# A change to a kernel

A Trainium2 kernel in Tile. Each change is traced through the code before it is run; then its result is given, and at the end why.

## The inputs

From the reference program:

~~~python
D_MODEL = 1024
BATCH = 1
SEQ = 128
DEPTH = 1
DEC_BATCH = 1
DEC_SEQ = 1024
PAST_LEN = 128
GRID_W = 64
HEAD_DIM = 64
N_HEADS_A = 8
N_KV_A = 2
N_HEADS_B = 8
N_KV_B = 2
WIDTH_A = N_HEADS_A * HEAD_DIM
WIDTH_B = N_HEADS_B * HEAD_DIM
MIX_WIDTH = WIDTH_A + WIDTH_B
KV_W_A = N_KV_A * HEAD_DIM
KV_W_B = N_KV_B * HEAD_DIM
SPLIT_SIZES = (WIDTH_A, KV_W_A, KV_W_A, WIDTH_A, WIDTH_B, KV_W_B, KV_W_B, WIDTH_B)
SPLIT_IDX = tuple(int(v) for v in np.cumsum(SPLIT_SIZES)[:-1])
IN_WIDTH = int(sum(SPLIT_SIZES))
Q_BLOCK = 128
WINDOW = 128
ROPE_THETA = 10000.0
EPS = 1e-6
NEG_INF = -1e30
kernel_name = "hybrid_parallel_gqa_window_diffusion_step"
_drawn_inputs = setup_inputs
def setup_inputs(seed: int = 0) -> dict:
    key = jax.random.key(seed)
    ks = jax.random.split(key, 20)
    f32 = jnp.float32
    nrm = lambda k, shape, s: jax.random.normal(k, shape, f32) * s
    return {
        "x_prompt": nrm(ks[0], (BATCH, SEQ, D_MODEL), 1.0),
        "x_sample": nrm(ks[1], (DEC_BATCH, DEC_SEQ, D_MODEL), 1.0),
        "cache_k_a": nrm(ks[2], (DEC_BATCH, DEPTH, PAST_LEN, N_KV_A, HEAD_DIM), 1.0),
        "cache_v_a": nrm(ks[3], (DEC_BATCH, DEPTH, PAST_LEN, N_KV_A, HEAD_DIM), 1.0),
        "cache_k_b": nrm(ks[4], (DEC_BATCH, DEPTH, PAST_LEN, N_KV_B, HEAD_DIM), 1.0),
        "cache_v_b": nrm(ks[5], (DEC_BATCH, DEPTH, PAST_LEN, N_KV_B, HEAD_DIM), 1.0),
        "c": nrm(ks[6], (DEC_BATCH, D_MODEL), 1.0),
        "c_ctx": nrm(ks[7], (D_MODEL,), 1.0),
        "w_mod": nrm(ks[8], (DEPTH, D_MODEL, 3 * D_MODEL), 0.02),
        "b_mod": nrm(ks[9], (DEPTH, 3 * D_MODEL), 0.02),
        "norm_gain": 1.0 + nrm(ks[10], (DEPTH, D_MODEL), 0.02),
        "w_in": nrm(ks[11], (DEPTH, D_MODEL, IN_WIDTH), D_MODEL ** -0.5),
        "qn_a": 1.0 + nrm(ks[12], (DEPTH, HEAD_DIM), 0.02),
        "kn_a": 1.0 + nrm(ks[13], (DEPTH, HEAD_DIM), 0.02),
        "qn_b": 1.0 + nrm(ks[14], (DEPTH, HEAD_DIM), 0.02),
        "kn_b": 1.0 + nrm(ks[15], (DEPTH, HEAD_DIM), 0.02),
        "sink_b": nrm(ks[16], (DEPTH, N_HEADS_B), 0.5),
        "w_out": nrm(ks[17], (DEPTH, MIX_WIDTH, D_MODEL), MIX_WIDTH ** -0.5),
    }
def setup_inputs(seed=0):
    import zlib
    import numpy as np
    out = dict(_drawn_inputs(seed))
    spreads = {}
    factors = {'cache_k_a': 8.0,
     'cache_v_a': 8.0,
     'cache_k_b': 7.668,
     'cache_v_b': 6.31,
     'norm_gain': 3.059,
     'qn_a': 8.0,
     'kn_a': 2.791,
     'qn_b': 8.0,
     'kn_b': 3.039,
     'sink_b': 8.0}
    for name, (base, spread) in spreads.items():
        noise = np.random.default_rng([zlib.crc32(name.encode()), seed]).standard_normal(out[name].shape)
        drawn = base * np.exp(spread * noise) if base else spread * noise
        out[name] = __import__('jax').numpy.asarray(drawn.astype(out[name].dtype))
    for name, factor in factors.items():
        out[name] = (out[name] * factor).astype(out[name].dtype)
    return out
~~~

## The kernel

This version passes the check below. Parts that the changes do not touch are left out, as marked.

~~~python
from contextlib import ExitStack
import numpy as np
import concourse.bass as bass
import concourse.tile as tile
from concourse import mybir
from concourse._compat import with_exitstack
F32 = mybir.dt.float32
F32R = mybir.dt.float32r
BF16 = mybir.dt.bfloat16
AF = mybir.ActivationFunctionType
ALU = mybir.AluOpType
AX = mybir.AxisListType
PSUM = bass.MemoryType.PSUM
DRAM = bass.MemoryType.DRAM
P = 128
D = 1024
KT = D // P
HD = 64
NT = 9
TOK = NT * P
NL = 8
GRID_W = 64
THETA = 10000.0
EPS = 1e-6
NEG = -1e30
CQ = {0: 0, 1: 1280}
CG = {0: 768, 1: 2048}
CKV = {0: 512, 1: 1792}
WRAW = 3
PROMPT_AT = 32
KS = (0, 1, 4, 5, 2, 3, 6, 7)
PL_DVE = (1, 2, 3)
SUMS_AT = (1, 2, 4)
LAG = 3
LEAD = 4
EARLY = (0, 2)
LOADED = 4
NAT_AT = (0, 1, 2, 3)
NAT_FIRST = (0, 1, 2, 3)
MX_AT = (-4, -3, -2, -2, -1, 4, 5, 5, 7, 7, 8, 8)
MX_FIRST = (0, 1, 2, 2, 3, 4, 4, 5, 6, 6, 7, 8)
PH_DVE = 0
MX_END = 10
SPLIT_LAG = 2
WO_LATE = {12: 8, 13: 9, 11: 21, 14: 22, 15: 23}
WO_STEPS = ((0, 4, 4), (1, 5, 5), (2, 6), (3, 7), (4, 8, 6), (5, 9), (6, 11), (7, 12, 10), (8, 13), (9, 14), (10, 16))
TURN = 2
PUT_LOW = 2
QUERY_AT = (0, 2, 3, 6)
PAD = 2
SECOND_FROM = 5
WARM = (8, 4)
LOADLEAD = 5
OUTRATE = 2.5
PADRATE = 3
ADDED = (4, 9)
POOL_LO = ("gb",)
NOG = 5
PES = 3
GATE_LATE = 2
END_AT = (1, 4, 6, 9)
PROMPT_END = (2, 4, 5, 7)
QTS = 5
PROMPT_LEAD = 4
EX_AT = (2, 2, 5)
ROWS_AT = (1, 1, 4, 6)
KV_ORDER = [0] + list(range(1, NT))
GATE_AT = (3, 7)
QUERY_LAST = (0, 1, 2, 4)
CACHE_AT = 8
VC_AT = 6
ONES_AT = 14
KEY_AT = (1, 3, 4)
KEY_TURN = 3
KEYS = 3
AHEAD = 3
THIRDS = [(0, 512), (512, 768), (768, TOK)]
GROUP = (1, 2, 4)
def place(t):
    return (t - 1) % NT
def in_order(tc, engines=None):
    last = {}
    for ins in tc.nc.cur_bb.bb.instructions:
        e = ins.engine
        if engines is not None and e not in engines:
            continue
        if e in last:
            tc.add_manual_dep(ins, last[e].name,
                              mybir.DependencyInfo(mybir.DependencyClass.NoSync, mybir.DependencyReason.DATA),
                              reason="in_order")
        last[e] = ins
@with_exitstack
def hybrid_step(ctx, tc, x_prompt, x_sample, cache_k_a, cache_v_a, cache_k_b, cache_v_b,
# ... lines 94 to 100 left out
    dram = ctx.enter_context(tc.tile_pool(name="dram", bufs=1, space=DRAM))
    q_dram = [[dram.tile([P, 1024], F32, name=f"qd{t}_{m}") for m in range(2)] for t in range(NT)]
    g_dram = dram.tile([16 * HD, TOK], F32, name="gd")
    gate_row = dram.tile([2, D], F32, name="gate_row")
    r_dram = [dram.tile([4, P], F32, name=f"rd{i}") for i in range(2 * NL)]
    agenda = {}
    now = [0]
    def later(n, f):
        agenda.setdefault(now[0] + n, []).append(f)
    def tick():
        now[0] += 1
        for f in agenda.pop(now[0], ()):
            f()
    ps = ctx.enter_context(tc.tile_pool(name="ps", bufs=1, space=PSUM))
    BANKS = {"A": 2, "B": 2, "C": 2, "D": 1, "E": 1}
    turn = {"mm": 0, "tr": 0}
    mm_tags = ["BAAB"]
    def bank(tag, name):
        return ps.tile([P, 512], F32, tag=tag, name=name, bufs=BANKS[tag])
    def bank_mm(name):
        turn["mm"] += 1
        return bank(mm_tags[0][turn["mm"] % len(mm_tags[0])], name)
    def bank_tr(name):
        turn["tr"] += 1
        return bank("DE"[turn["tr"] % 2], name)
    cst = ctx.enter_context(tc.tile_pool(name="cst", bufs=1))
    ident_r = cst.tile([P, P], F32R, name="ident_r")
    ident_b = cst.tile([P, P], BF16, name="ident_b")
    few = ctx.enter_context(tc.tile_pool(name="few", bufs=1, side="right"))
    sink = few.tile([P, 8], F32, name="sink")
    nsink = few.tile([P, 8], F32, name="nsink")
    mhalf = few.tile([P, 8], F32, name="mhalf")
    nc.vector.memset(mhalf, -0.5)
    m_nat = [few.tile([P, 4], F32R, name=f"m_nat{i}") for i in range(2)]
    diag = few.tile([4, 4], F32, name="diag")
    few.tile([P, 8], F32, name="pad0")
    def rsqrt_mean(pool, ss, n, width, name):
        ms = pool.tile([P, width], F32, tag="ms", name=f"ms_{name}")
        nc.vector.tensor_scalar(ms, ss, 1.0 / n, EPS, op0=ALU.mult, op1=ALU.add)
        r = pool.tile([P, width], F32, tag="rs", name=f"rs_{name}")
        nc.gpsimd.tensor_tensor(r, ms, mhalf[:, :width], op=ALU.pow)
        return r
    p1 = ExitStack()
    hp = ctx.enter_context(tc.tile_pool(name="hT", bufs=1))
    h_tile = {}
    for i, (a, b) in enumerate(THIRDS):
        for lo in range(2):
            for c in range(0, KT, GROUP[i]):
                h_tile[lo, i, c] = hp.tile([P, GROUP[i], b - a], F32R, tag=f"h{lo}{i}{c}", name=f"h{lo}_{i}_{c}")
    def h_at(lo, i, k, to):
        c = k - k % GROUP[i]
        return h_tile[lo, i, c][:, k - c, to]
    def third(ts):
        for i, (a, b) in enumerate(THIRDS):
            if a <= ts.start and ts.stop <= b:
                return i, slice(ts.start - a, ts.stop - a)
    sm = p1.enter_context(tc.tile_pool(name="sm", bufs=1))
    gain4 = sm.tile([P, 4, HD], F32, name="gain4")
    gsw4 = sm.tile([P, 4, HD], F32, name="gsw4")
    a_mod = sm.tile([P, KT, 2], F32, name="a_mod")
    b_col = sm.tile([P, KT, 2], F32, name="b_col")
    silc = sm.tile([P, 16], F32, name="silc")
    sm.tile([P, 16], F32, name="pad1")
    wrp = p1.enter_context(tc.tile_pool(name="wr", bufs=WRAW))
    wp = p1.enter_context(tc.tile_pool(name="w", bufs=8))
    class Weights:
        def __init__(self, cols, tag):
            self.pools = [(wrp, WRAW)] * KT
            self.cols, self.tag, self.hi, self.lo, self.raw = cols, tag, [], [], []
        def load(self):
            k = len(self.raw)
            if k == KT:
                return
            pool, bufs = self.pools[k]
            raw = pool.tile([P, 512], F32, tag="raw", name=f"raw{self.tag}_{k}", bufs=bufs)
            o = 0
            for c0, n in self.cols:
                nc.sync.dma_start(raw[:, o : o + n], w_in[P * k : P * k + P, c0 : c0 + n])
                o += n
            self.raw.append(raw)
        def load_all(self):
            for _ in range(sum(n for _, n in set(self.pools))):
                self.load()
        def split(self, eng=None):
            k = len(self.hi)
            h = wp.tile([P, 512], F32R, tag="whi", name=f"whi{self.tag}_{k}")
            l = wp.tile([P, 512], F32R, tag="wlo", name=f"wlo{self.tag}_{k}")
            nc.scalar.copy(h, self.raw[k])
            eng = eng or (nc.gpsimd if self.tag in POOL_LO and k % 2 else nc.vector)
            eng.tensor_tensor(l, self.raw[k], h, op=ALU.subtract)
            self.hi.append(h)
            self.lo.append(l)
            self.load()
    W_QA = Weights([(CQ[0], 512)], "qa")
    W_QB = Weights([(CQ[1], 512)], "qb")
    W_GA = Weights([(CG[0], 512)], "ga")
    W_KV = Weights([(CKV[0], 256), (CKV[1], 256)], "kv")
    W_GB = Weights([(CG[1], 512)], "gb")
    def project(out, w, t, k):
        i, tok = third(slice(P * place(t), P * place(t) + P))
        nc.tensor.matmul(out, h_at(0, i, k, tok), w.hi[k], start=(k == 0), stop=False)
        nc.tensor.matmul(out, h_at(0, i, k, tok), w.lo[k], start=False, stop=False)
        nc.tensor.matmul(out, h_at(1, i, k, tok), w.hi[k], start=False, stop=(k == KT - 1))
    def gate_products(out, w, ch, ts, k, first=True, last=True, part=None):
        cs = slice(P * ch, P * ch + P)
        if part != 1:
            gate_high(out, w, cs, ts, k, first)
        if part != 0:
            i, to = third(ts)
            nc.tensor.matmul(out, w.hi[k][:, cs], h_at(1, i, k, to), start=False, stop=(k == KT - 1 and last))
    def gate_high(out, w, cs, ts, k, first):
        i, to = third(ts)
        nc.tensor.matmul(out, w.hi[k][:, cs], h_at(0, i, k, to), start=(k == 0 and first), stop=False)
        nc.tensor.matmul(out, w.lo[k][:, cs], h_at(0, i, k, to), start=False, stop=False)
    beside = [0.0, 0.0, []]
    def block(out, mm, nxt, end):
        for half in range(2):
            tick()
            for k in range(4 * half, 4 * half + 4):
                mm(k)
                if end and k >= SPLIT_LAG:
                    nxt.split()
                beside[0] += beside[1]
                while beside[0] >= 1.0 and beside[2]:
                    beside[0] -= 1.0
                    beside[2].pop(0)()
        if end:
            for k in range(SPLIT_LAG):
                nxt.split()
    sg_tile = []
    def put_gates(pg, m, ch, ts):
        n = ts.stop - ts.start
        sg = sg_tile[-1](f"sg{m}_{ch}_{ts.start}")[:, 0:n]
        nc.scalar.activation(sg, pg, AF.Silu)
        r0 = 512 * m + P * ch
        (nc.scalar, nc.sync)[m].dma_start(g_dram[r0 : r0 + P, ts], sg)
    def put_pair(pg, ch):
        sg = sg_tile[-1](f"sgp{ch}")
        nc.scalar.activation(sg, pg, AF.Silu)
        nc.scalar.dma_start(g_dram[P * ch : P * ch + 2 * P, 512:768].rearrange("(c p) n -> p c n", p=P),
                            sg.rearrange("p (c n) -> p c n", c=2))
    def gates(w, m, nxt, thirds):
        pieces = [(ch, slice(a, b)) for a, b in thirds for ch in range(4)]
        for ch, ts in pieces:
            pg = bank_mm(f"pg{m}_{ch}_{ts.start}")[:, 0 : ts.stop - ts.start]
            block(pg, lambda k: gate_products(pg, w, ch, ts, k), nxt, nxt and (ch, ts) == pieces[-1])
            later(1, lambda pg=pg, ch=ch, ts=ts: put_gates(pg, m, ch, ts))
            yield
    FIRST = [1, 2, 3, 4, 5, 6]
    with tc.tile_pool(name="st", bufs=2, side="right") as st:
        ident = st.tile([P, P], F32, name="ident", bufs=1)
        nc.sync.dma_start(ident, k_ident)
        nc.vector.tensor_copy(ident_r, ident)
        nc.vector.tensor_copy(ident_b, ident)
        nc.gpsimd.tensor_copy(diag, ident[0:4, 0:4])
        colt = st.tile([P, 48], F32, name="colt", bufs=1)
        nc.sync.dma_start(colt, cols)
        st.tile([P, 16], F32, name="pad3", bufs=1)
        wm = []
        def load_wm(j):
            w = st.tile([P, KT, 2, P], F32, tag="wm", name=f"wm{j}", bufs=3)
            for ks in (slice(0, 4), slice(4, 8)) if j == 0 else (slice(0, 8),):
                nc.sync.dma_start(w[:, ks], w_mod_ss[j][:, ks])
            wm.append(w)
        nc.scalar.activation(silc, colt[:, 0:16], AF.Silu)
        bsc1 = st.tile([P, 8], F32, name="bsc1", bufs=1)
        st.tile([P, 24], F32, name="pad4", bufs=1)
        nc.vector.tensor_scalar(bsc1, colt[:, 32:40], 1.0, None, op0=ALU.add)
        sil2 = silc.rearrange("p (c k) -> p k c", c=2)
        sil32 = st.tile([P, KT, 32], F32, name="sil32", bufs=1)
        nc.gpsimd.memset(sil32, 0.0)
        nc.vector.tensor_copy(sil32[:, :, 0:2], sil2)
        mrows, pmod = {}, {}
        def modulate_rows(j):
            pm = pmod[j] = bank_tr(f"pm{j}")
            for k in range(KT):
                a = 32 * (k % 4)
                nc.tensor.matmul(pm[a : a + 32, 0:256], sil32[:, k, :], wm[j][:, k].rearrange("p s n -> p (s n)"),
                                 start=(k < 4), stop=(k >= 4), tile_position=(0, a))
            mrows[j] = st.tile([P, 256], F32, tag="mrows", name=f"mrows{j}")
            (nc.scalar.copy if j > 1 else nc.vector.tensor_copy)(mrows[j], pm[:, 0:256])
        def modulate(j):
            pm = pmod.pop(j)[:, 256:512]
            for s in range(2):
                cs = slice(P * s, P * s + P)
                nc.tensor.transpose(pm[:, cs], mrows[j][:, cs], ident)
            m4 = st.tile([P, 2, 2], F32, tag="m4", name=f"m4_{j}")
            nc.vector.tensor_reduce(m4, pm.rearrange("p (s g c) -> p s c g", s=2, c=32)[:, :, 0:2, :], axis=AX.X,
                                    op=ALU.add)
            nc.vector.tensor_scalar(a_mod[:, j, :], m4[:, 0], bsc1[:, j : j + 1], colt[:, 16 + j : 17 + j],
                                    op0=ALU.add, op1=ALU.mult)
            nc.vector.tensor_scalar(b_col[:, j, :], m4[:, 1], colt[:, 24 + j : 25 + j], None, op0=ALU.add)
        xn, rx, px = {}, {}, {}
        xT = st.tile([P, KT, TOK], F32, name="xT", bufs=1)
        def load_x(t):
            xn[t] = st.tile([P, D], F32, tag="xn", name=f"xn{t}", bufs=4)
            nc.sync.dma_start(xn[t], x_tile[t])
        def squares(t):
            sq = st.tile([P, D], BF16, tag="sq", name=f"sq{t}", bufs=1)
            ss = st.tile([P, 1], F32, tag="ss", name=f"ss{t}")
            nc.scalar.activation(sq, xn[t], AF.Square, accum_out=ss)
            ms = st.tile([P, 1], F32, tag="ms", name=f"msx{t}")
            nc.gpsimd.tensor_scalar(ms, ss, 1.0 / D, EPS, op0=ALU.mult, op1=ALU.add)
            rx[t] = st.tile([P, 1], F32, tag="rs", name=f"rsx{t}", bufs=4)
            nc.gpsimd.tensor_tensor(rx[t], ms, mhalf[:, 0:1], op=ALU.pow)
        def scaled(t):
            nc.vector.tensor_scalar(xn[t], xn[t], rx.pop(t), None, op0=ALU.mult)
        def turned_tile(t, tags, between=None):
            for c in range(2):
                if c and between:
                    between()
                px[t, c] = bank(tags[c], f"px{t}_{c}")
                for i in range(4):
                    k = 4 * c + i
                    nc.tensor.transpose(px[t, c][:, P * i : P * i + P], xn[t][:, P * k : P * k + P], ident)
        def keep(t, c, copy):
            at = slice(P * place(t), P * place(t) + P)
            copy(xT[:, 4 * c : 4 * c + 4, at], px.pop((t, c)).rearrange("p (k n) -> p k n", n=P))
        def modulated(j, t0, n, cond):
            w = P * n
            dst = slice(P * place(t0), P * place(t0) + w)
            i, to = third(dst)
            a, b = (x[:, j, cond : cond + 1] for x in (a_mod, b_col))
            hf = st.tile([P, 512], F32, tag="hf", name=f"hf{j}_{t0}", bufs=3)
            nc.scalar.activation(h_at(0, i, j, to), xT[:, j, dst], AF.Identity, scale=a, bias=b)
            nc.vector.tensor_scalar(hf[:, :w], xT[:, j, dst], a, b, op0=ALU.mult, op1=ALU.add)
            nc.gpsimd.tensor_tensor(h_at(1, i, j, to), hf[:, :w], h_at(0, i, j, to), op=ALU.subtract)
        for t in (1, 2, 3, 4):
            load_x(t)
# ... lines 330 to 339 left out
        def warm(n):
            idle = bank("D", "idle")
            for _ in range(n):
                nc.tensor.matmul(idle, ident_b, ident_b.unsqueeze(1).to_broadcast([P, 4, P]), start=True, stop=True)
        second = [x for k in range(KT) for x in ((k, 7, 2, 0), (k, 0, 1, 1))]
        def first_gates(ch, k, part=None):
            gate_products(big[ch], W_GA, ch, slice(0, 512), k, part=part)
        def next_gates(ch, k):
            o = 256 * (ch % 2)
            gate_products(small[ch // 2][:, o : o + 256], W_GA, ch, slice(512, 768), k, ch % 2 == 0, ch % 2 == 1)
        def more():
            if second:
                modulated(*second.pop(0))
# ... lines 353 to 376 left out
        sg_tile.append(lambda n: st.tile([P, 512], F32, tag="sg", name=n))
        rest = {3: 7, 4: 8, 5: 0}
        for j in range(1, KT + 2):
# ... lines 380 to 433 left out
            if KT - 2 <= j < KT:
                raw = st.tile([P, KT, 2, P], F32, tag="wm", name=f"raw_qa{j}", bufs=3).rearrange(
# ... lines 436 to 460 left out
    def rope_products(pool, qn, nh, tab_c, tab_s, t, name, bufs=2):
        cb = tab_c[:, t - 1, :].unsqueeze(1).to_broadcast([P, nh, HD])
        ra = pool.tile([P, nh, HD], F32, tag="ra", name=f"ra_{name}", bufs=bufs)
        nc.vector.tensor_tensor(ra, qn, cb, op=ALU.mult)
        rb = pool.tile([P, nh, HD], F32, tag="rb", name=f"rb_{name}", bufs=bufs)
        rv = rb.rearrange("p h (b s f) -> p h b s f", s=2, f=16)
        qv = qn.rearrange("p h (b s f) -> p h b s f", s=2, f=16)
        sv = tab_s[:, t - 1, :].rearrange("p (b s f) -> p b s f", s=2, f=16)
        for s in range(2):
            nc.vector.tensor_tensor(rv[:, :, :, s, :], qv[:, :, :, 1 - s, :],
                                    sv[:, :, s, :].unsqueeze(1).to_broadcast([P, nh, 2, 16]), op=ALU.mult)
        return ra, rb
    def rope_tables(pool, which, wait):
        out = []
        for n, src, g in (("tcos", k_cos, gain4), ("tsin", k_sin, gsw4)):
            tab = pool.tile([P, NL, HD], F32, name=f"{n}{which}", bufs=1)
            nc.sync.dma_start(tab, src)
            later(wait, lambda tab=tab, g=g: nc.vector.tensor_tensor(
                tab, tab, g[:, which, :].unsqueeze(1).to_broadcast([P, NL, HD]), op=ALU.mult))
            out.append(tab)
        return out
    with tc.tile_pool(name="qt", bufs=2, side="right") as qt:
        for w in (W_QB, W_KV):
            w.pools = [(qt, KT)] * KT
        sil32 = qt.tile([P, KT, 32], F32, name="sil32g", bufs=1)
# ... lines 486 to 488 left out
        def gate_sum(n, pg):
            for a in range(0, P, 32):
                nc.vector.tensor_tensor(bg[n], pg[a : a + 2], bg[n], op=ALU.add)
            nc.sync.dma_start(gate_row[:, 512 * n : 512 * n + 512], bg[n])
        def gate_rows(n):
            pg = bank_mm(f"pgate{n}")
            for k in range(KT):
                a = 32 * (k % 4)
                nc.tensor.matmul(pg[a : a + 32], sil32[:, k, :], wg[2 * n + k // 4][:, k % 4, :],
                                 start=(k < 4), stop=(k >= 4), tile_position=(0, a))
            later(1, lambda: gate_sum(n, pg))
        def load_wg(i):
            n, b = divmod(i, 2)
            wg.append(qt.tile([P, 4, 512], F32, tag="wg", name=f"wg{i}"))
            nc.sync.dma_start(wg[i], w_mod_g[512 * b : 512 * b + 512, 512 * n : 512 * n + 512].rearrange(
                "(k p) n -> p k n", p=P))
        def query(pq, m, t, tabs, n=1):
# ... lines 506 to 508 left out
            def squares():
                sq = qt.tile([P, 8, HD], F32, tag="sq", name=f"sq{nm}")
                nc.scalar.activation(sq, pqv, AF.Square)
                ss = qt.tile([P, 8], F32, tag="ss", name=f"ss{nm}")
                nc.vector.tensor_reduce(ss, sq, axis=AX.X, op=ALU.add)
                v["r"] = rsqrt_mean(qt, ss, HD, 8, nm)
            def scale():
                qn = qt.tile([P, 8, HD], F32, tag="qn", name=f"qn{nm}")
                nc.vector.tensor_tensor(qn, pqv, v["r"].unsqueeze(2).to_broadcast([P, 8, HD]), op=ALU.mult)
                v["qn"] = qn
                if t:
                    v["rot"] = rope_products(qt, qn, 8, *tabs[m], t, nm)
            def rotated():
                qf = qt.tile([P, 4, 2, HD], F32, tag="qf", name=f"qf{nm}", bufs=3)
                out = qf.rearrange("p h g d -> p g h d")
                pair = lambda a: a.rearrange("p (g h) d -> p g h d", g=2)
                if t:
                    nc.vector.tensor_tensor(out, *(pair(a) for a in v["rot"]), op=ALU.add)
                else:
                    nc.vector.tensor_tensor(
                        out, pair(v["qn"]), gain4[:, 2 * m, :].unsqueeze(1).unsqueeze(1).to_broadcast([P, 2, 4, HD]),
                        op=ALU.mult)
                v["qf"] = qf
            def turned():
                ptq = bank_tr(f"pt{nm}")
                for h in range(4):
                    nc.tensor.transpose(ptq[:, P * h : P * h + P], v["qf"][:, h].rearrange("p g d -> p (g d)"),
                                        ident_r.bitcast(F32))
                qo = [qt.tile([P, 512], F32R, tag=f"qo{i}", name=f"qo{i}{nm}") for i in range(2)]
                nc.scalar.copy(qo[0], ptq)
                put(qo[0], 0)
                later(1, lambda: low(ptq, qo))
            def low(ptq, qo):
                nc.vector.tensor_tensor(qo[1], ptq, qo[0], op=ALU.subtract)
                later(PUT_LOW, lambda: put(qo[1], 1))
            def put(part, i):
                for g in range(2):
                    nc.scalar.dma_start(q_dram[t][m][64 * i : 64 * i + 64, 512 * g : 512 * g + 512],
                                       part[64 * g : 64 * g + 64].bitcast(F32))
# ... lines 548 to 550 left out
        for m in range(2):
            w, nxt = ((W_QA, W_QB), (W_QB, W_KV))[m]
            ts = list(range(1, NT)) + [0]
            for t in ts:
# ... lines 555 to 557 left out
                if (m, t) in ((0, ts[-2]), (1, ts[GATE_AT[0]])):
# ... lines 559 to 561 left out
                    if n == 0:
                        bgt = qt.tile([34, 512], F32, name="bg", bufs=1)
# ... lines 564 to 572 left out
        vc = wrp.tile([P, 512], F32, tag="raw", name="vc")[:, 0:256].rearrange("p (m g d) -> p m g d", m=2, g=2)
# ... lines 574 to 583 left out
    kv = ctx.enter_context(tc.tile_pool(name="kv", bufs=1, side="right"))
    kha = kv.tile([P, 2, 9, P], F32R, name="kha")
    kla = kv.tile([68, 2, 9, P], F32R, name="kla")
    khb = kv.tile([P, 2, 12, P], F32R, name="khb")
    klb = kv.tile([P, 2, 12, P], F32R, name="klb")
    khp = kv.tile([P, 4, P], F32R, name="khp")
    klp = kv.tile([P, 4, P], F32R, name="klp")
    v_hi = kv.tile([P, 2, 20, 2, HD], F32R, name="v_hi")
    ones_v = kv.tile([P, HD], F32R, name="ones_v")
    POS = [0, 2, 3, 5, 6, 8, 9, 11]
    def window(t):
        return (0 if t == 1 else POS[t - 2]), (12 if t == NL else POS[t] + 1)
    def split_values(src, j):
        nc.vector.tensor_tensor(v_hi[:, :, j : j + 2, 1, :], src, v_hi[:, :, j : j + 2, 0, :], op=ALU.subtract)
    with tc.tile_pool(name="kt", bufs=2) as kt:
        W_GB.pools[WRAW : WRAW + 2] = [(kt, 2)] * 2
        sg_tile.append(lambda n: kt.tile([P, 512], F32, tag="kh", name=n, bufs=KEYS))
# ... lines 601 to 606 left out
        for n, src in (("kcos", k_cos), ("ksin", k_sin)):
            tabs.append(kt.tile([P, NL, HD], F32, name=n, bufs=1))
            nc.sync.dma_start(tabs[-1], src)
        def two(a):
            return a.unsqueeze(2).to_broadcast([P, 4, 2, HD])
        def put_keys(k2, blk, idx, nm, n):
            def turned():
# ... lines 614 to 621 left out
                else:
                    nc.scalar.copy(kha[:, :, blk, :], p4[:, 0:2])
                    low = [(kla[0:64, :, blk, :], p4[0:64, 0:2], kha[0:64, :, blk, :])]
                    if blk == 0:
                        for g in range(2):
                            four = p4[:, 2 + g].unsqueeze(1).to_broadcast([P, 4, P])
                            nc.scalar.copy(khb[:, g, 1::3, :], four)
                            low.append((klb[:, g, 1::3, :], four, khb[:, g, 1::3, :]))
                    else:
                        at = POS[blk - 1]
                        nc.scalar.copy(khb[:, :, at, :], p4[:, 2:4])
                        low.append((klb[:, :, at, :], p4[:, 2:4], khb[:, :, at, :]))
                later(1, lambda: [nc.vector.tensor_tensor(*a, op=ALU.subtract) for a in low])
            later(n + KEY_TURN, turned)
        def put_values(src, t):
            j = 2 * t if t else 18
            nc.scalar.copy(v_hi[:, :, j : j + 2, 0, :], src)
            later(1, lambda: split_values(src, j))
        def key(pk, t, idx):
# ... lines 641 to 643 left out
            def squares():
                sq = kt.tile([P, 2, 2, HD], F32, tag="sq", name=f"sq{nm}", bufs=1)
                nc.scalar.activation(sq, pkv[:, :, 0], AF.Square)
                ss = kt.tile([P, 4], F32, tag="ss", name=f"ss{nm}")
                nc.vector.tensor_reduce(ss, sq.rearrange("p m g d -> p (m g) d"), axis=AX.X, op=ALU.add)
                v["r"] = rsqrt_mean(kt, ss, HD, 4, nm)
                put_values(pkv[:, :, 1], t)
                if t == 0:
                    vn = kt.tile([P, 4, HD], F32, name="vn", bufs=1).rearrange("p (m g) d -> p m g d", m=2)
                    nc.scalar.copy(vn, pkv[:, :, 1])
                    for m in range(2):
                        nc.sync.dma_start((new_v_a, new_v_b)[m][0, 0], vn[:, m])
            def scale():
                kn = kt.tile([P, 4, HD], F32, tag="kn", name=f"kn{nm}", bufs=1)
                for m in range(2):
                    for g in range(2):
                        i = 2 * m + g
                        nc.vector.scalar_tensor_tensor(kn[:, i], pkv[:, m, 0, g], v["r"][:, i : i + 1],
                                                       gain4[:, 2 * m + 1, :], op0=ALU.mult, op1=ALU.mult)
                v["kn"] = kn
                if t:
                    v["rot"] = rope_products(kt, kn, 4, *tabs, t, nm, 1)
            def final():
                k2 = kt.tile([P, 4, 2, HD], F32, tag="kh", name=f"k2{nm}", bufs=KEYS)
                if t:
                    nc.vector.tensor_tensor(k2, *(two(a) for a in v["rot"]), op=ALU.add)
                else:
                    nc.vector.tensor_copy(k2, two(v["kn"]))
                    for m in range(2):
                        nc.sync.dma_start((new_k_a, new_k_b)[m][0, 0], k2[:, 2 * m : 2 * m + 2, 0])
                put_keys(k2, t if t else -1, idx, nm, 0)
                tick_now()
            for d, f in zip(KEY_AT, (squares, scale, final)):
                later(d, f)
        def tick_now():
            for f in agenda.pop(now[0], ()):
                f()
        def cached():
            k2 = kt.tile([P, 4, 2, HD], F32, tag="kh", name="k2c", bufs=KEYS)
            nc.scalar.copy(k2, two(kc))
            put_keys(k2, 0, 0, "c", 0)
            tick_now()
        later(CACHE_AT, cached)
        later(VC_AT, lambda: nc.scalar.copy(v_hi[:, :, 0:2, 0, :], vc))
        later(VC_AT + 1, lambda: split_values(vc, 0))
        for n, t in enumerate(KV_ORDER):
# ... lines 690 to 699 left out
        later(1, lambda: sg_tile.append(lambda n: wrp.tile([P, 512], F32, tag="raw", name=n)))
# ... lines 701 to 703 left out
    qs = ctx.enter_context(tc.tile_pool(name="qs", bufs=2, side="right"))
    qs.tile([P, 8], F32, name="pad2", bufs=1)
    qp = ctx.enter_context(tc.tile_pool(name="qp", bufs=2, side="right"))
    units = [(t, m, g) for t in range(1, NT) for g in range(2) for m in range(2)]
    units[PROMPT_AT:PROMPT_AT] = [(0, m, g) for g in range(2) for m in range(2)]
    NU = len(units)
    qtile, qbtile, mxtile, sgl = {}, {}, {}, {}
    penat = {}
    qp2 = []
    def u_load(i):
        t, m, g = units[i]
        more = i % QTS > 3
        qt_ = (qp2[0] if more else qp).tile([P, 512], F32R, tag="qt", name=f"qt{i}", bufs=QTS - 4 if more else 4)
        nc.sync.dma_start(qt_.bitcast(F32), q_dram[t][m][:, 512 * g : 512 * g + 512])
        qtile[i] = qt_
    def max_items(i):
        t, m, g = units[i]
        out = []
        def item(h, b):
            if h == 0 and b == 0:
                mxtile[i] = qs.tile([P, 4, 3], F32, tag="mx", name=f"mx{i}", bufs=3)
# ... lines 725 to 735 left out
        def finish():
            qb_ = qp.tile([68, 512], F32R, tag="qb", name=f"qb{i}", bufs=2)
            nc.sync.dma_start(qb_[0:64, :].bitcast(F32), q_dram[t][m][0:64, 512 * g : 512 * g + 512])
            qbtile[i] = qb_
            mx = mxtile.pop(i)
            mn = m_nat[i // 2 % 2]
            if t > 0:
                m4 = qs.tile([P, 4], F32, tag="m4", name=f"m4{i}", bufs=3)
                nc.vector.tensor_reduce(m4, mx, axis=AX.X, op=ALU.max)
            else:
                m4 = mx[:, :, 0]
            nc.vector.tensor_scalar(mn, m4, -1.0, None, op0=ALU.mult)
            later(TURN, transpose)
        def transpose():
            pt = bank("A", f"ptm{i}")
            nc.tensor.transpose(pt[0:4, 0:P].bitcast(F32R), m_nat[i // 2 % 2], ident_r)
            nc.vector.tensor_tensor(qbtile[i][64:68, :].rearrange("p (h n) -> p h n", h=4),
                                    pt[0:4, 0:P].unsqueeze(1).to_broadcast([4, 4, P]),
                                    diag.unsqueeze(2).to_broadcast([4, 4, P]), op=ALU.mult)
        for h in range(4 if t else 1):
            for b in range(3 if t > 0 else 1):
                out.append(lambda h=h, b=b: item(h, b))
        return out, finish
    def weight_items(i):
        t, m, g = units[i]
        v = {}
        def small(name):
            return qs.tile([P, 4], F32, tag=name, name=f"{name}{i}")
        def first(n):
            if t:
                penat[i] = qp2[0].tile([P, 4, 512], F32, tag="pen", name=f"pen{i}")[:, :, 0:n]
            else:
                penat[i] = w3.tile([P, 512], F32, tag="pe", name=f"pen{i}", bufs=PES).rearrange(
                    "p (h n) -> p h n", h=4)
            for x in ("nm", "sum", "ex", "inv"):
                v[x] = small(x)
        def exp(h, s, scale):
            nc.scalar.activation(penat[i][:, h], s, AF.Exp, bias=v["nm"][:, h : h + 1], scale=scale,
                                 accum_out=v["sum"][:, h : h + 1])
        def item(h):
# ... lines 776 to 784 left out
            nc.vector.tensor_tensor_reduce(s, s, mask[:, m0 : m0 + n], -1.0, nsink[:, 4 * g + h : 4 * g + h + 1],
                                           op0=ALU.add, op1=ALU.min, accum_out=v["nm"][:, h : h + 1])
            later(1, lambda: exp(h, s, -1.0))
        def prompt():
            first(P)
            s = bank("A", f"sn{i}")
            for h in range(4):
                hs = slice(P * h, P * h + P)
                nc.tensor.matmul(s[:, hs], qtile[i][:, hs], khp[:, 2 + g, :], start=True, stop=False)
                nc.tensor.matmul(s[:, hs], qtile[i][:, hs], klp[:, 2 + g, :], start=False, stop=True)
            mx = small("mx4")
            nc.vector.tensor_reduce(mx, s.rearrange("p (h n) -> p h n", h=4), axis=AX.X, op=ALU.max)
            nc.vector.scalar_tensor_tensor(v["nm"], mx, -1.0, nsink[:, 4 * g : 4 * g + 4], op0=ALU.mult, op1=ALU.min)
            for h in range(4):
                exp(h, s[:, P * h : P * h + P], 1.0)
        def finish():
            nc.gpsimd.tensor_tensor(v["ex"], v["nm"], sink[:, 4 * g : 4 * g + 4], op=ALU.add)
            if t:
                later(EX_AT[0], sinks)
                later(EX_AT[1], total)
                later(EX_AT[2], divide)
            else:
                sinks()
                later(1, total)
                later(1, divide)
        def sinks():
            nc.scalar.activation(v["ex"], v["ex"], AF.Exp)
        def total():
            nc.gpsimd.tensor_tensor(v["sum"], v["sum"], v["ex"], op=ALU.add)
        def divide():
            nc.vector.reciprocal(v["inv"], v["sum"])
            if t == 0:
                for h in range(4):
                    nc.vector.tensor_scalar(penat[i][:, h], penat[i][:, h], v["inv"][:, h : h + 1], None, op0=ALU.mult)
                return
            later(ROWS_AT[0], turned)
            later(ROWS_AT[1], put)
            later(ROWS_AT[2], rows)
            later(ROWS_AT[3], lambda: nc.gpsimd.tensor_tensor(sgl[i], sgl[i], v["rows"], op=ALU.mult))
        def turned():
            v["pt"] = bank("A", f"pti{i}")[0:4, 0:P]
            nc.tensor.transpose(v["pt"], v["inv"], ident_r.bitcast(F32))
        def put():
            iv = spare[0:4, 512 : 512 + P]
            nc.scalar.copy(iv, v["pt"])
            nc.sync.dma_start(r_dram[i // 2], iv)
        def rows():
            v["rows"] = spare[:, 512:768].rearrange("p (c n) -> p c n", c=2)
            for s in range(2):
                nc.sync.dma_start(v["rows"][HD * s : HD * s + HD],
                                  r_dram[i // 2].rearrange("(c s) n -> s c n", s=2)[s : s + 1].to_broadcast([HD, 2, P]))
        return ([lambda h=h: item(h) for h in range(4)] if t else [prompt]), finish
    wo_raw, wo_parts, wo_big = {}, {}, {}
    STAGE = {0: (1, 0, 7), 1: (0, 0, 7), 2: (1, 0, 6), 3: (0, 0, 6), 4: (1, 0, 7), 5: (0, 0, 7), 6: (1, 0, 7),
             7: (0, 1, 6), 8: (1, 1, 6), 9: (1, 1, 4), 10: (0, 1, 6)}
    def h_slot(lo, i, c, name):
        t = hp.tile([P, GROUP[i], THIRDS[i][1] - THIRDS[i][0]], F32R, tag=f"h{lo}{i}{c}", name=name)
        return t.rearrange("p k n -> p (k n)")
    def load_wo(i, pool=None):
        n, k = divmod(i, KT)
        if i in STAGE:
            wo_raw[i] = h_slot(*STAGE[i], f"wraw{i}").bitcast(F32)
        else:
            wo_raw[i] = pool.tile([P, 512], F32, tag="yt", name=f"wraw{i}")
        nc.sync.dma_start(wo_raw[i], w_out[P * k : P * k + P, 512 * n : 512 * n + 512])
    def wo_place(lo, i):
        if i < 8:
            return h_slot(lo, 0, i, f"wo{lo}_{i}")
        if i < 12:
            return h_slot(lo, 1, 2 * (i - 8), f"wo{lo}_{i}")
        a, o = divmod(4 * lo + i - 12, 3)
        if a not in wo_big:
            wo_big[a] = h_slot(a // 2, 2, 4 * (a % 2), f"wo_big{a}")
        return wo_big[a][:, 512 * o : 512 * o + 512]
    def split_wo(i):
        raw = wo_raw.pop(i)
        hi, lo = (wo_place(j, i) for j in range(2))
        wo_parts[i] = hi, lo
        nc.vector.tensor_copy(hi, raw)
        (nc.gpsimd if i % 2 else nc.vector).tensor_tensor(lo, raw, hi, op=ALU.subtract)
    mask = qp.tile([P, 512], BF16, name="mask", bufs=1)
    mask32 = wrp.tile([P, 512], F32, tag="raw", name="mask32")
# ... lines 867 to 874 left out
    def wo_step(i, *then):
        split_wo(i)
        for j in then:
            load_wo(j)
# ... lines 879 to 881 left out
        later(at, lambda i=i, then=then: wo_step(i, *then))
    for n, _ in enumerate(gb):
        if n == 4:
            for i in (7, 8, 9):
                load_wo(i)
    for f in beside[2]:
        f()
    tick()
    p1.close()
    nc.scalar.add_instruction(mybir.InstLoadActFuncSet(
        name=nc.get_next_instruction_name(), engine=mybir.EngineType.Activation, act_func_set_id=6))
    qp2.append(ctx.enter_context(tc.tile_pool(name="qp2", bufs=1, side="right")))
    w3 = ctx.enter_context(tc.tile_pool(name="w3", bufs=4, side="right"))
    spare = h_slot(1, 2, 4, "spare").bitcast(F32)
    wo_big[2] = h_slot(1, 2, 0, "wo_big2")
    gate = spare[:, 0:512], wo_big[2].bitcast(F32)[:, 1024:1536]
    for n in range(2):
        nc.sync.dma_start(gate[n], gate_row[0:1, 512 * n : 512 * n + 512].to_broadcast([P, 512]))
    ogp = ctx.enter_context(tc.tile_pool(name="ogp", bufs=NOG, side="right"))
    w2 = ctx.enter_context(tc.tile_pool(name="w2", bufs=2, side="right"))
    acc_tile = [w2.tile([P, 512], F32, name=f"acc{c}", bufs=1) for c in range(2)]
    def blocks(t, m, g):
        if t == 0:
            k = (khp[:, g, :], klp[0:68, g, :]) if m == 0 else 0
            return [(k, v_hi[:, m, 18 + g])]
        if m == 0:
            return [((kha[:, g, b, :], kla[:, g, b, :]), v_hi[:, 0, 2 * b + g]) for b in range(9)]
        p0, p1_ = window(t)
        at = {p: b + 1 for b, p in enumerate(POS)}
        return [(p - p0, v_hi[:, 1, 2 * at.get(p, 0) + g]) for p in range(p0, p1_)]
    pvb, og = {}, {}
    nsl = [0]
    outq, held = [], [0]
    def load_gate(i):
        if i < NU:
            t, m, g = units[i]
            sgl[i] = w2.tile([P, 2, P], F32, tag="sgl", name=f"sgl{i}")
            h0 = HD * (8 * m + 4 * g)
            nc.sync.dma_start(
                sgl[i], g_dram[h0 : h0 + 4 * HD, P * place(t) : P * place(t) + P].rearrange("(c p) n -> p c n", p=P))
    def parts_tiles(i, b):
        return [w3.tile([P, 512], F32R, tag=n, name=f"{n}{i}_{b}") for n in ("ph", "pl")]
    def scores(i, b, blk):
        t, m, g = units[i]
        s = bank("B", f"st{i}_{b}")
        ph, pl = parts_tiles(i, b)
        if m == 1:
            o = P * blk[0]
            for h in range(4):
                nc.tensor.transpose(s[:, P * h : P * h + P], penat[i][:, h, o : o + P], ident_r.bitcast(F32))
            nc.scalar.copy(ph, s)
            later(1, lambda: nc.vector.tensor_tensor(pl, s, ph, op=ALU.subtract))
            return ph, pl
        kh, kl = blk[0]
        nc.tensor.matmul(s, kh, qtile[i], start=True, stop=False)
        nc.tensor.matmul(s, kl, qbtile[i], start=False, stop=True)
        pe = w3.tile([P, 512], F32, tag="pe", name=f"pe{i}_{b}", bufs=PES)
        nc.scalar.activation(pe, s, AF.Exp)
        if i == 0 and b < PH_DVE:
            nc.vector.tensor_copy(ph, pe)
        else:
            nc.scalar.copy(ph, pe)
        if b in PL_DVE:
            later(1, lambda: nc.vector.tensor_tensor(pl, pe, ph, op=ALU.subtract))
        else:
            nc.gpsimd.tensor_tensor(pl, pe, ph, op=ALU.subtract)
        if t == 0:
            later(2, lambda: row_sums(i, ph, pl))
        else:
            later(1, lambda: add_up(i, b, pe))
        return ph, pl
    adding, scaled = {}, {}
    def add_up(i, b, pe):
        c = b >= ADDED[0]
        eng = (nc.gpsimd, nc.vector)[c]
        if b in (0, ADDED[0]):
            adding[i, c] = pe
            return
        acc = acc_tile[c]
        eng.tensor_tensor(acc, adding[i, c], pe, op=ALU.add)
        adding[i, c] = acc
        if b < 8:
            return
        hi = []
        def whole():
            nc.gpsimd.tensor_tensor(acc, acc, adding[i, 0], op=ALU.add)
        def high():
            hi.append(parts_tiles(i, 9))
            nc.scalar.copy(hi[0][0], acc)
        def low():
            nc.gpsimd.tensor_tensor(hi[0][1], acc, hi[0][0], op=ALU.subtract)
        whole()
        for n, f in zip(SUMS_AT, (high, low, lambda: row_sums(i, *hi[0]))):
            later(n, f)
    def row_sums(i, *parts):
        ss = bank("A", f"ss{i}")
        for j, a in enumerate(parts):
            nc.tensor.matmul(ss[0:HD], ones_v, a, start=(j == 0), stop=(j == 1))
        iv = w2.tile([P, 2 * P], F32, tag="iv", name=f"iv{i}", bufs=1)
        def inverse():
            for s in range(2):
                h = slice(HD * s, HD * s + HD)
                nc.scalar.activation(iv[h].rearrange("p (c n) -> p c n", c=2),
                                     ss[0:HD].rearrange("p (c s n) -> p s c n", s=2, n=P)[:, s], AF.Ln)
            nc.scalar.activation(iv, iv, AF.Exp, scale=-1.0)
            if t:
                scale()
        def scale():
            nc.gpsimd.tensor_tensor(sgl[i], sgl[i], iv.rearrange("p (c n) -> p c n", c=2), op=ALU.mult)
        t = units[i][0]
        if t == 0:
            scaled[i] = scale
        later(1, inverse)
    def values(i, b, last, blk, ph, pl):
        t, m, g = units[i]
        _, vh = blk
        if b == 0:
            pvb[i] = bank("C", f"pv{i}")
        pv = pvb[i]
        two = vh.rearrange("p s d -> p (s d)")
        nc.tensor.matmul(pv, two, ph, start=(b == 0), stop=False)
        nc.tensor.matmul(pv, two, pl, start=False, stop=last)
        if not last:
            return
        v = {}
        def inverse():
            v["rs"] = w2.tile([64, 512], F32, tag="rs", name=f"rs{i}", bufs=1)
            nc.scalar.copy(v["rs"], pv[64:128, :])
        def gated():
            rs = v["rs"]
            o = 768 + 256 * (i % 3)
            of = spare[:, o : o + 256].rearrange("p (c n) -> p c n", c=2)
            pvv = pv[0:64, :].rearrange("p (c s n) -> p c s n", s=2, n=P)
            srv = rs.rearrange("p (c s n) -> p c s n", s=2, n=P)
            for s in range(2):
                nc.vector.tensor_tensor(of[64 * s : 64 * s + 64], pvv[:, :, s, :], srv[:, :, s, :],
                                        op=ALU.add)
            if i in scaled:
                scaled[i]()
            nc.gpsimd.tensor_tensor(of, of, sgl.pop(i), op=ALU.mult)
            later(GATE_LATE, lambda: load_gate(i + 2))
            v["of"] = of
        def parts():
            while held[0] == NOG:
                outq.pop(0)()
            held[0] += 1
            oh = ogp.tile([P, 2, P], F32R, tag="ogh", name=f"ogh{i}")
            ol = ogp.tile([P, 2, P], F32R, tag="ogl", name=f"ogl{i}")
            nc.scalar.copy(oh, v["of"])
            og[t, 2 * m + g] = oh, ol
            later(1, lambda: nc.gpsimd.tensor_tensor(ol, v["of"], oh, op=ALU.subtract))
        ends = END_AT if t else PROMPT_END
        for n, f in zip(ends, (inverse, gated, parts)):
            later(n, f)
        if m == 1:
            later(ends[3], lambda: outq.extend(out_items(t, g)))
    po, yt, gt = {}, {}, {}
    def load_sum(t, n):
        hs = slice(512 * n, 512 * n + 512)
        yt[n] = w2.tile([P, 512], F32, tag="yt", name=f"yt{t}_{n}")
        nc.sync.dma_start(yt[n], x_tile[t][:, hs])
        gt[n] = gate[n]
        if t == 0:
            gt[n] = w3.tile([P, 512], F32, tag="pe", name=f"gt{n}", bufs=PES)
            nc.sync.dma_start(gt[n], gate_row[1:2, hs].to_broadcast([P, 512]))
    def out_items(t, g):
        last = t == units[-1][0]
        def mm(n, k, p):
            if k == KS[0] and p == 0:
                po[n] = bank("DE"[n], f"po{t}_{n}")
            if n == 0 and k == KS[4] and p == 0:
                for j in range(2):
                    load_sum(t, j)
            oh, ol = (a[:, k % 2, :] for a in og[t, k // 2])
            a, lo = ((oh, 0), (oh, 1), (ol, 0))[p]
            nc.tensor.matmul(po[n], a, wo_parts[KT * n + k][lo], start=(k == KS[0] and p == 0),
                             stop=(k == KS[-1] and p == 2))
            if n == 1 and k % 2 == 1 and p == 2:
                held[0] -= 1
            if k == KS[-1] and p == 2:
                for q in (slice(0, 256), slice(256, 512)) if last and n else (slice(0, 512),):
                    nc.vector.tensor_tensor(po[n][:, q], po[n][:, q], gt[n][:, q], op=ALU.mult)
                    nc.vector.tensor_tensor(yt[n][:, q], po[n][:, q], yt[n][:, q], op=ALU.add)
                    nc.sync.dma_start(y_tile[t][:, 512 * n + q.start : 512 * n + q.stop], yt[n][:, q])
        ks = KS[4 * g : 4 * g + 4]
        return [lambda n=n, k=k, p=p: mm(n, k, p)
                for kk in ((ks[:2], ks[2:]) if last else (ks,)) for n in range(2) for k in kk for p in range(3)]
    slots, start = [], []
    for i in range(NU):
        start.append(len(slots))
        bl = blocks(*units[i])
        slots += [(i, b, b == len(bl) - 1, blk) for b, blk in enumerate(bl)]
        slots += [None] * (PAD - len(bl))
    due = {}
    def put(s, f):
        due.setdefault(s, []).append(f)
    for i, (t, m, g) in enumerate(units):
        if i in EARLY:
            continue
# ... lines 1081 to 1090 left out
        if i >= LOADED:
            first = max(start[i - QTS + 1] - 1, at[0] - LOADLEAD, 0)
            assert first < at[0] or first == 0, (i, first, at)
            put(first, lambda i=i: u_load(i))
        for s, f in zip(at, items):
            put(s, f)
        put(end, done)
    credit, live = 0.0, []
    load_gate(0)
    load_gate(1)
    for s in range(len(slots) + LAG + PROMPT_END[3]):
        tick()
        if s < len(slots):
            live.append((slots[s], slots[s] and scores(slots[s][0], slots[s][1], slots[s][3])))
        for n, at in WO_LATE.items():
            if s == at:
                load_wo(n, w2)
                later(3, lambda n=n: split_wo(n))
        for f in due.get(s, ()):
            f()
        rate = OUTRATE if s < len(slots) and slots[s] else PADRATE
        credit = min(credit + rate, 6.0) if outq else 0.0
        while outq and credit >= 1.0:
            outq.pop(0)()
            credit -= 1.0
        if s >= LAG and live:
            slot, parts = live.pop(0)
            if slot:
                values(*slot, *parts)
# ... lines 1120 to 1143 left out
def _layout(c, c_ctx, norm_gain, b_mod, w_mod):
    cols = np.concatenate([a.reshape(-1, P) for a in (c, c_ctx, norm_gain, b_mod)]).T
    w = w_mod[0].reshape(KT, P, 3, KT, P)
    ss = np.stack([w[:, :, 1], w[:, :, 0]], axis=2).transpose(3, 1, 0, 2, 4)
    return {"cols": cols, "w_mod_ss": ss, "w_mod_g": w_mod[0][:, 2 * D :]}
_INS = ["x_prompt", "x_sample", "cache_k_a", "cache_v_a", "cache_k_b", "cache_v_b", "cols", "w_mod_ss", "w_mod_g",
        "b_mod", "w_in", "qn_a", "kn_a", "qn_b", "kn_b", "sink_b", "w_out"]
_OUTS = [((1, 128, 1024), "float32"), ((1, 1024, 1024), "float32")] + [((1, 1, 128, 2, 64), "float32")] * 4
def kernel(**inputs):
# ... lines 1153 to 1162 left out
    for name, a in given.items():
        a = _np.ascontiguousarray(a)
        arrays[f"in_{name}_dram"] = a
        args.append(nc.dram_tensor(f"in_{name}_dram", a.shape, _mybir.dt.from_np(a.dtype), kind="ExternalInput").ap())
    for i, (shape, dtype) in enumerate(_OUTS):
        dt = _mybir.dt.from_np(_np.dtype(dtype))
        args.append(nc.dram_tensor(f"out_{i}_dram", shape, dt, kind="ExternalOutput").ap())
# ... lines 1170 to 1174 left out
~~~

## The check

Each version is built for the chip and then run in the instruction-level simulator with its race detector on. The run must end, and the outputs must be finite and agree with the reference within bounds. A version can fail by a data race, a semaphore race, a deadlock, NaN or inf, wrong values, a read of memory that it has not written, or a refusal by the build. The simulator fills memory that was never written with NaN and refuses most reads of bytes that still belong to an earlier tile. Tile gives a tile its slot at its first write; tiles of one tag take their slots in the order in which the code first writes them, while other ready work may be reordered; a deadlock over slots is found when the kernel is built. The race detector takes semaphore waits and drains, with what follows from them, as order. Queue order serves between TensorE's matmuls and transposes, except in the row-tile case below; on another engine it does not order a compute instruction's write after an earlier compute instruction's read, whatever the distance. It also counts as data races, when nothing orders them, two engines on one PSUM bank and 32-partition quadrant, reads included; two matmuls from different row tiles of one tiling mode into one bank and quadrant; and two Pool instructions in which different Q7 cores both read or both write the same 16 partitions, the cores being counted from each operand's start partition. A wait on an engine's compute instruction covers its earlier compute instructions. Most reads of SBUF or PSUM bytes last written under another tensor's name are refused, padding included.

## Change 1, to the kernel above

~~~diff
--- before.py
+++ after.py
@@ -30,7 +30,7 @@
 PROMPT_AT = 32
 KS = (0, 1, 4, 5, 2, 3, 6, 7)
 PL_DVE = (1, 2, 3)
-SUMS_AT = (1, 2, 4)
+SUMS_AT = (1,3,6)
 LAG = 3
 LEAD = 4
 EARLY = (0, 2)
@@ -950,7 +950,7 @@
         else:
             later(1, lambda: add_up(i, b, pe))
         return ph, pl
-    adding, scaled = {}, {}
+    adding, scaling = {}, {}
     def add_up(i, b, pe):
         c = b >= ADDED[0]
         eng = (nc.gpsimd, nc.vector)[c]
@@ -984,13 +984,7 @@
                 nc.scalar.activation(iv[h].rearrange("p (c n) -> p c n", c=2),
                                      ss[0:HD].rearrange("p (c s n) -> p s c n", s=2, n=P)[:, s], AF.Ln)
             nc.scalar.activation(iv, iv, AF.Exp, scale=-1.0)
-            if t:
-                scale()
-        def scale():
-            nc.gpsimd.tensor_tensor(sgl[i], sgl[i], iv.rearrange("p (c n) -> p c n", c=2), op=ALU.mult)
-        t = units[i][0]
-        if t == 0:
-            scaled[i] = scale
+            scaling[i] = iv.rearrange("p (c n) -> p c n", c=2)
         later(1, inverse)
     def values(i, b, last, blk, ph, pl):
         t, m, g = units[i]
@@ -1016,11 +1010,16 @@
             for s in range(2):
                 nc.vector.tensor_tensor(of[64 * s : 64 * s + 64], pvv[:, :, s, :], srv[:, :, s, :],
                                         op=ALU.add)
-            if i in scaled:
-                scaled[i]()
-            nc.gpsimd.tensor_tensor(of, of, sgl.pop(i), op=ALU.mult)
+            v["of"] = of
+            if t and m == 0:
+                later(1, gate_on)
+            else:
+                gate_on()
+        def gate_on():
+            if m == 0:
+                nc.gpsimd.tensor_tensor(sgl[i], sgl[i], scaling.pop(i), op=ALU.mult)
+            nc.gpsimd.tensor_tensor(v["of"], v["of"], sgl.pop(i), op=ALU.mult)
             later(GATE_LATE, lambda: load_gate(i + 2))
-            v["of"] = of
         def parts():
             while held[0] == NOG:
                 outq.pop(0)()
~~~

### Trace

1. The hunks, in order.
 - `SUMS_AT = (1,3,6)`: moves `high`, `low` and `row_sums` of each sample unit with m=0. Tags ph/pl, bank tag A and tag iv are touched.
 - `adding, scaling = {}, {}`: renames the dictionary, which now holds an access pattern of iv.
 - `row_sums`: `scale` is removed and `inverse` only stores `scaling[i]`. Tag iv has `bufs=1`, shape [128,256] F32.
 - `gated`: sets `v["of"]` and calls or postpones `gate_on`.
 - `gate_on`: two Pool multiplies over sgl, iv and the `spare` region, then the postponed `load_gate(i + 2)`.

2. Ticks for a sample unit, m=0, starting at slot S with 9 blocks. `scores(i,8)` is at S+8, and `later(1, lambda: add_up(i, b, pe))` puts `whole` at S+9. Then `high` is at S+10, `low` at S+12, `row_sums` at S+15, and `later(1, inverse)` gives S+16. `values` of the last block is at S+8+LAG = S+11. END_AT gives the `rs` copy at S+12, `gated` at S+15 and `parts` at S+17. `later(1, gate_on)` gives S+16.

3. Does `scaling.pop(i)` find its key at S+16, where `inverse` and `gate_on` share the tick? Both are appended during tick S+15. `row_sums` entered the list for S+15 at S+9, and `gated` entered it at S+11. So `row_sums` runs first, `inverse` is appended before `gate_on`, and the key exists. `parts` at S+17 reads `v["of"]` after the multiply at S+16 in code order, and the tracked dependency orders ACT behind Pool.

4. Other branches of `gate_on`. With m=1 the weights were already scaled through `v["rows"]`, so `if m == 0` skips the pop, and `gate_on` runs inside `gated` as before. With t=0, m=0 and start Q: `row_sums` is at Q+2, `inverse` at Q+3, `values` at Q+3 and `gated` at Q+7 (PROMPT_END 4). The key is set four ticks earlier. Operands are SBUF F32 on Pool with matching [128,2,128] shapes, which is legal.

5. sgl, `bufs=2`. `load_gate(i+2)` for a sample m=0 unit moves from S+17 to S+18. Its next reader in the tightest case is unit 32, whose `gate_on` comes at S+19 (step 7 gives its start), so the Python entry exists in time. Sample units following sample units have far more room.

6. iv, `bufs=1`, between sample units: is the order of first writes still that of the units? Unit 0 starts at 0, so iv0 is first written at 16 and read at 16. Unit 1 is (1,1,0): `window(1)` is 0 to POS[1]+1 = 3, so 3 slots. Unit 2 starts at 12 and iv2 is written at 28. A middle t gives at least the same distance. iv0 is read long before iv2 is written, so this stretch holds.

7. The last m=0 sample unit against the prompt. `units[PROMPT_AT:PROMPT_AT]` with 32 sample units appends the prompt at the end. Unit 30 is (8,0,1), start S, 9 slots. Unit 31 is (8,1,1): `window(8)` is POS[6]=9 to 12, so 3 slots, at S+9. Unit 32 is (0,0,0), starting at S+12.
 - iv30: `row_sums` at S+15, first written by the Ln at S+16, read by `gate_on` of unit 30 at S+16.
 - iv32: `row_sums` at S+12+2 = S+14, first written at S+15, read by `gate_on` of unit 32 at S+12+7 = S+19.
 With the old `SUMS_AT` ending in 4, iv30 was written and consumed at S+14, one tick ahead of iv32. Now iv32 is written first in code order.

8. What follows for the single slot? iv32 takes it at S+15. iv30's first write, the ACT Ln at S+16, must wait for iv32's release, which depends on all accessors of iv32. The last of these is the Pool multiply in `gate_on` of unit 32, issued at S+19.
 - On Pool, `gate_on` of unit 30 (S+16) stands ahead of `gate_on` of unit 32 (S+19) and reads iv30, which is not written.
 - On ACT, the Ln for iv30 (S+16) stands ahead of `nc.scalar.copy(v["rs"], pv[64:128, :])` of unit 32 at S+12+3+2 = S+17. That copy feeds `gated` and the `of` multiplied in `gate_on` of unit 32.
 Either queue closes a cycle: iv30's write needs iv32's release, that needs `gate_on(32)`, and that stands behind work needing iv30.

9. Could reordering open the cycle? Tiles of one tag keep the code's first-write order, so iv30 cannot go before iv32. An escape would need both ACT and Pool to run unit 32's later work around unit 30's blocked work. The file carries `in_order`, which ties each instruction to the preceding one of its engine. Its call is not among the printed lines, so which engines it covers is not settled here. Order kept on ACT or on Pool alone suffices for the cycle. The Trainium skill's PSUM page calls the ScalarE and GpSimd queues strict FIFO, so the chip would not free it either once issued in that order.

10. Remaining places. ss32 (S+14) and ss30 (S+15) hold bank A slots. ss30's bank is freed only by the blocked Ln, which tightens a two-bank tag further. ph/pl at `high` and `low` shift by at most a tick in a four-slot tag and are consumed by `row_sums`, which does not need iv. `of` lies at `i % 3`: units 30 and 32 use different thirds, so no conflict arises. iv34 comes at S+16+3 = S+19. Its `inverse` was appended at S+18, after `gated` of unit 32 was appended at S+15, so it follows `gate_on` of unit 32.

11. Weighing. Operands, keys and shapes are sound, and no unordered access was found. The one fault is the reversed first writes of the one-slot iv at the sample-to-prompt boundary, with a cycle through ACT and Pool. It depends only on fixed tick counts. The forecast is a deadlock over slots, met when the kernel is built. The remaining doubt is a scheduler free to move both queues.

Verdict before the run: it deadlocks (chance of passing: 7 in 100).

### Result

The version deadlocked.

~~~text
DeadlockException: Deadlock detected!
Tile sgl32_8166 (needed by I-8167, InstDMACopy from kernel.py::920) is waiting for a slot of tag 'sgl' of pool 'w2' (bufs=2); all of that tag's slots are held by sgl30_7883, sgl31_7929.
Tile iv30_8111 (needed by I-8129, InstActivation from kernel.py::984) is waiting for a slot of tag 'iv' of pool 'w2' (bufs=1); all of that tag's slots are held by iv32_8070.
Tile pv33_8160 (needed by I-8161, InstMatmult from kernel.py::996) is waiting for a slot of tag 'C' of pool 'ps' (bufs=2); all of that tag's slots are held by pv31_8057, pv32_8126.
If the tiles on a line above must be live at the same time, raise bufs= for their tag or give some of them another tag.
  line 1169, in kernel: with _tile.TileContext(nc) as tc:
~~~

## Trying a fix

Steps 7 and 8 found it: `iv30_8111` waits at kernel.py::984 for tag `iv` (bufs=1), held by `iv32_8070`; `sgl32` and `pv33` queue behind. `SUMS_AT = (1,3,6)` set it off. Delaying the prompt's `row_sums` restores the order, keeping later sums and the buffer count.

~~~diff
--- before.py
+++ after.py
@@ -947,5 +947,5 @@
             nc.gpsimd.tensor_tensor(pl, pe, ph, op=ALU.subtract)
         if t == 0:
-            later(2, lambda: row_sums(i, ph, pl))
+            later(4, lambda: row_sums(i, ph, pl))
         else:
             later(1, lambda: add_up(i, b, pe))
~~~

`iv30` is written and read at S+16; `iv32` is written at S+17 and read at S+19. `iv34` follows at S+21 and is read at S+23. No space is added. `ph32` and `pl32` live until S+16, one tick past `values`, and `ph34` comes after that release. The bank A slots shift by two ticks among left-out placements of prompt work, which is the main doubt, but each release still precedes the next need. Chance of passing: 87 in 100.

The patched version passed the check.

The run confirms the cause and that 4 is enough; the patched version was not run on a chip. The patch cures the fault by restoring the order of first writes, and keeps `SUMS_AT = (1,3,6)` and the postponed `gate_on`. It gives up two ticks of earliness in the prompt's row sums, for unit 34 too. A second `iv` buffer might also serve, if memory has room, but it was not run. The forecast's bank A clause rests on left-out placements. The try's words that `sgl32` queues behind are too weak: the multiply that must release `iv32` also reads `sgl32`, so `sgl32` is a link of the cycle.

## Why change 1 failed

The text under "The check" gives the rule: tiles of one tag are first written in code order. The message adds that a tile waits for its slot's holder. With one buffer, the earlier tile in code must therefore be fully read without help from the later one. Before change 1, unit 30's `scale()` inside `inverse` consumed its tile at S+14, one tick ahead of unit 32's first write.

On a chip. The build stops while the instructions are being ordered, so no program exists and nothing reaches a chip.

The trace in hindsight. The forecast was right. Steps 7 and 8 decided it, and their ticks recount correctly. Step 1 is false in one clause: the first entry of `SUMS_AT` stays 1, so `high` does not move, and only `low` and `row_sums` do, as step 2 counts. Step 4 is loose on m=1: `v["rows"]` multiplies `sgl`, not the weights, and only the prompt scales its weights, in `divide`; that the pop is skipped stands. Neither touches the verdict. Step 5 is incomplete: it judged sgl by when "the Python entry exists" and never followed its two slots, though the message shows sgl32 waiting for sgl30 and sgl31. The load of `sgl32` needs the slot of `sgl30` or of `sgl31`, and unit 32's multiply needs that load. The multiply that writes `sgl32` waits for such a slot, and `sgl30` is released only after unit 30's multiplies, which need `iv30`; this alone does not close the cycle, since `sgl31` holds the other slot and unit 31's multiplies do not read `iv30`. Step 8 closed the cycle by ACT and Pool order, which the message does not print; step 9 says that the `in_order` call is unseen, so that part stayed an assumption. Step 8 is false that either queue closes the cycle, and step 9 that order on ACT alone suffices by that path: the `rs` copy feeds only the second multiply of `gate_on`, through `of`, while `iv32` is read by the first, which needs only `sgl32` and `iv32`. The result settles the doubt in step 11 that the scheduler might escape. The trace named no second fault, and the patched version showed none.

To carry over. When a change moves the first write or the last read of a tile whose tag has few slots, one above all, compute the first-write and last-read ticks of neighbouring units where the unit type changes. Follow every other tile that the holder's last reader needs, here `sgl`, back to its own slot holders.
